# Splitting part of the mixer's input weights and the low-rank weights during the first feed-forward block, parking them in DRAM and fetching them back in the mixing stage

A Trainium2 kernel in Tile, reviewed for correctness before it was run.

## The reference

~~~python
import math
import jax, jax.numpy as jnp
from jax import lax
import numpy as np
D_MODEL = 2048
BATCH = 1
SEQ = 256
DEPTH = 1
DEC_BATCH = 8
DEC_SEQ = 1
PAST_LEN = 2048
PAGE_SIZE = 128
HEAD_DIM = 64
ATT_WIDTH = D_MODEL // 2
N_Q_HEADS = ATT_WIDTH // HEAD_DIM
N_KV_HEADS = 4
GQA_GROUP = N_Q_HEADS // N_KV_HEADS
KV_WIDTH = N_KV_HEADS * HEAD_DIM
RWKV_WIDTH = D_MODEL - ATT_WIDTH
RWKV_HEADS = RWKV_WIDTH // HEAD_DIM
WINDOW = 128
BLOCK = 128
N_BUCKETS = 32
MAX_DISTANCE = 128
DECAY_LORA = 64
AAA_LORA = 64
GATE_LORA = 128
D_FF = 5504
ATT_COLS = ATT_WIDTH + 2 * KV_WIDTH
SHIFT_COLS = 3 * RWKV_WIDTH + DECAY_LORA + AAA_LORA + GATE_LORA
IN_COLS = ATT_COLS + SHIFT_COLS
RMS_EPS = 1e-5
GN_EPS = 64e-5
FFN_RES = 0.5
kernel_name = "hymba_swa_sink_rwkv7_macaron_step"
def rmsnorm(x, g):
    xf = x.astype(jnp.float32)
    y = xf * lax.rsqrt(jnp.mean(xf * xf, axis=-1, keepdims=True) + RMS_EPS)
    return (y * g.astype(jnp.float32)).astype(x.dtype)
def swiglu(x, wg, wu, wd):
    return (jax.nn.silu(x @ wg) * (x @ wu)) @ wd
def t5_bucket(dist):
    n = jnp.maximum(dist, 0)
    max_exact = N_BUCKETS // 2
    nf = jnp.maximum(n, 1).astype(jnp.float32)
    large = max_exact + (jnp.log(nf / max_exact) / math.log(MAX_DISTANCE / max_exact)
                         * (N_BUCKETS - max_exact)).astype(jnp.int32)
    large = jnp.minimum(large, N_BUCKETS - 1)
    return jnp.where(n < max_exact, n, large)
def sink_attention(q, k, v, dist, valid, rel_bias, sinks):
    bias = rel_bias.astype(jnp.float32)[t5_bucket(dist)]
    bias = jnp.transpose(bias, (2, 0, 1)).reshape(N_KV_HEADS, GQA_GROUP, *dist.shape)
    s = jnp.einsum('...qhgd,...khd->...hgqk', q, k).astype(jnp.float32) * (HEAD_DIM ** -0.5) + bias
    s = jnp.where(valid[..., None, None, :, :], s, -jnp.inf)
    sink = sinks.astype(jnp.float32).reshape(N_KV_HEADS, GQA_GROUP)[:, :, None, None]
    m = jnp.maximum(jnp.max(s, axis=-1, keepdims=True), sink)
    p = jnp.exp(s - m)
    denom = jnp.sum(p, axis=-1, keepdims=True) + jnp.exp(sink - m)
    return jnp.einsum('...hgqk,...khd->...qhgd', (p / denom).astype(v.dtype), v)
def swa_prompt(q, k, v, rel_bias, sinks):
    B, S = q.shape[:2]
    nb = S // BLOCK
    qb = q.reshape(B, nb, BLOCK, N_KV_HEADS, GQA_GROUP, HEAD_DIM)
    pad = ((0, 0), (BLOCK, 0), (0, 0), (0, 0))
    kp = jnp.pad(k, pad).reshape(B, nb + 1, BLOCK, N_KV_HEADS, HEAD_DIM)
    vp = jnp.pad(v, pad).reshape(B, nb + 1, BLOCK, N_KV_HEADS, HEAD_DIM)
    kc = jnp.concatenate([kp[:, :-1], kp[:, 1:]], axis=2)
    vc = jnp.concatenate([vp[:, :-1], vp[:, 1:]], axis=2)
    qi = jnp.arange(BLOCK)[:, None]
    kj = jnp.arange(2 * BLOCK)[None, :]
    dist = BLOCK + qi - kj
    blk = jnp.arange(nb)[:, None, None]
    valid = (dist >= 0) & (dist <= WINDOW) & ((blk > 0) | (kj >= BLOCK))
    o = sink_attention(qb, kc, vc, dist, valid, rel_bias, sinks)
    L = min(WINDOW, S)
    return o.reshape(B, S, ATT_WIDTH), k[:, S - L:], v[:, S - L:]
def swa_decode(q, k, v, k_buf, v_buf, rel_bias, sinks):
    B, T = q.shape[:2]
    L = k_buf.shape[1]
    kc = jnp.concatenate([k_buf.astype(k.dtype), k], axis=1)
    vc = jnp.concatenate([v_buf.astype(v.dtype), v], axis=1)
    qi = jnp.arange(T)[:, None]
    kj = jnp.arange(L + T)[None, :]
    dist = L + qi - kj
    valid = (dist >= 0) & (dist <= WINDOW)
    o = sink_attention(q.reshape(B, T, N_KV_HEADS, GQA_GROUP, HEAD_DIM), kc, vc, dist, valid, rel_bias, sinks)
    return o.reshape(B, T, ATT_WIDTH), kc[:, -L:], vc[:, -L:]
def wkv_scan(S0, r, logw, k, v, kk, a):
    xs = tuple(jnp.swapaxes(t, 0, 1) for t in (r, logw, k, v, kk, a))
    def step(S, inp):
        r_t, lw_t, k_t, v_t, kk_t, a_t = inp
        sa = jnp.einsum('bhij,bhj->bhi', S, -kk_t)
        S = (S * jnp.exp(lw_t)[:, :, None, :] + sa[..., None] * (kk_t * a_t)[:, :, None, :]
             + v_t[..., None] * k_t[:, :, None, :])
        return S, jnp.einsum('bhij,bhj->bhi', S, r_t)
    S, ys = lax.scan(step, S0.astype(jnp.float32), xs)
    return S, jnp.swapaxes(ys, 0, 1)
def rwkv_time_mix(proj, shift0, wkv0, mu, w0, w2, a0, a2, g2, k_k, k_a, r_k, ln_w, ln_b):
    f32 = jnp.float32
    B, T = proj.shape[:2]
    prev = jnp.concatenate([shift0[:, None].astype(proj.dtype), proj[:, :-1]], axis=1)
    xm = (proj + mu * (prev - proj)).astype(f32)
    o1, o2, o3 = RWKV_WIDTH, 2 * RWKV_WIDTH, 3 * RWKV_WIDTH
    o4, o5 = o3 + DECAY_LORA, o3 + DECAY_LORA + AAA_LORA
    r, k, v = xm[..., :o1], xm[..., o1:o2], xm[..., o2:o3]
    wl, al, gl = xm[..., o3:o4], xm[..., o4:o5], xm[..., o5:]
    w = -jax.nn.softplus(-(w0.astype(f32) + jnp.tanh(wl) @ w2.astype(f32))) - 0.5
    logw = -jnp.exp(w)
    a = jax.nn.sigmoid(a0.astype(f32) + al @ a2.astype(f32))
    g = jax.nn.sigmoid(gl) @ g2.astype(f32)
    kk = k * k_k.astype(f32)
    k = k * (1.0 + (a - 1.0) * k_a.astype(f32))
    hs = lambda t: t.reshape(B, T, RWKV_HEADS, HEAD_DIM)
    r, logw, k, v, kk, a = hs(r), hs(logw), hs(k), hs(v), hs(kk), hs(a)
    kk = kk / jnp.maximum(jnp.sqrt(jnp.sum(kk * kk, axis=-1, keepdims=True)), 1e-12)
    S, y = wkv_scan(wkv0, r, logw, k, v, kk, a)
    mean = jnp.mean(y, axis=-1, keepdims=True)
    var = jnp.mean((y - mean) ** 2, axis=-1, keepdims=True)
    yn = ((y - mean) * lax.rsqrt(var + GN_EPS)).reshape(B, T, RWKV_WIDTH) * ln_w.astype(f32) + ln_b.astype(f32)
    bonus = jnp.sum(r * k * r_k.astype(f32), axis=-1, keepdims=True) * v
    out = (yn + bonus.reshape(B, T, RWKV_WIDTH)) * g
    return out, proj[:, -1], S
def trunk_layer(x, attend, shift0, wkv0, lp):
    (n1, f1g, f1u, f1d, nm, w_in, sinks, mu, w0, w2, a0, a2, g2,
     k_k, k_a, r_k, ln_w, ln_b, w_out, n2, f2g, f2u, f2d) = lp
    B, T = x.shape[:2]
    x = x + FFN_RES * swiglu(rmsnorm(x, n1), f1g, f1u, f1d)
    h = rmsnorm(x, nm)
    proj = h @ w_in
    q = proj[..., :ATT_WIDTH].reshape(B, T, N_Q_HEADS, HEAD_DIM)
    k = proj[..., ATT_WIDTH:ATT_WIDTH + KV_WIDTH].reshape(B, T, N_KV_HEADS, HEAD_DIM)
    v = proj[..., ATT_WIDTH + KV_WIDTH:ATT_COLS].reshape(B, T, N_KV_HEADS, HEAD_DIM)
    o_att, k_buf, v_buf = attend(q, k, v, sinks)
    o_rwkv, shift, S = rwkv_time_mix(proj[..., ATT_COLS:], shift0, wkv0, mu, w0, w2, a0, a2, g2,
                                     k_k, k_a, r_k, ln_w, ln_b)
    mixed = jnp.concatenate([o_att, o_rwkv.astype(o_att.dtype)], axis=-1)
    x = x + mixed @ w_out
    x = x + FFN_RES * swiglu(rmsnorm(x, n2), f2g, f2u, f2d)
    return x, k_buf, v_buf, S, shift
def setup_inputs(seed: int = 0) -> dict:
    key = jax.random.key(seed)
    ks = jax.random.split(key, 32)
    f32 = jnp.float32
    nrm = lambda k, shape, s: s * jax.random.normal(k, shape, f32)
    L_win = min(WINDOW, PAST_LEN)
    ramp = (jnp.arange(RWKV_WIDTH, dtype=f32) / (RWKV_WIDTH - 1)) ** 0.85
    return {
        "x_prompt": nrm(ks[0], (BATCH, SEQ, D_MODEL), 1.0),
        "x_sample": nrm(ks[1], (DEC_BATCH, DEC_SEQ, D_MODEL), 1.0),
        "cache_k": nrm(ks[2], (DEPTH, DEC_BATCH, L_win, N_KV_HEADS, HEAD_DIM), 1.0),
        "cache_v": nrm(ks[3], (DEPTH, DEC_BATCH, L_win, N_KV_HEADS, HEAD_DIM), 1.0),
        "state_wkv": nrm(ks[4], (DEPTH, DEC_BATCH, RWKV_HEADS, HEAD_DIM, HEAD_DIM), 0.5),
        "state_shift": nrm(ks[5], (DEPTH, DEC_BATCH, SHIFT_COLS), 1.0),
        "rel_bias": nrm(ks[6], (N_BUCKETS, N_Q_HEADS), 0.5),
        "ffn1_norm": 1.0 + nrm(ks[7], (DEPTH, D_MODEL), 0.02),
        "ffn1_w_gate": nrm(ks[8], (DEPTH, D_MODEL, D_FF), D_MODEL ** -0.5),
        "ffn1_w_up": nrm(ks[9], (DEPTH, D_MODEL, D_FF), D_MODEL ** -0.5),
        "ffn1_w_down": nrm(ks[10], (DEPTH, D_FF, D_MODEL), D_FF ** -0.5),
        "mix_norm": 1.0 + nrm(ks[11], (DEPTH, D_MODEL), 0.02),
        "w_in": nrm(ks[12], (DEPTH, D_MODEL, IN_COLS), D_MODEL ** -0.5),
        "attn_sinks": nrm(ks[13], (DEPTH, N_Q_HEADS), 0.5),
        "shift_mu": jax.random.uniform(ks[14], (DEPTH, SHIFT_COLS), f32),
        "decay_w0": -6.0 + 5.0 * ramp[None, :] + nrm(ks[15], (DEPTH, RWKV_WIDTH), 0.05),
        "decay_w2": nrm(ks[16], (DEPTH, DECAY_LORA, RWKV_WIDTH), 0.1 * DECAY_LORA ** -0.5),
        "aaa_a0": nrm(ks[17], (DEPTH, RWKV_WIDTH), 0.1),
        "aaa_a2": nrm(ks[18], (DEPTH, AAA_LORA, RWKV_WIDTH), AAA_LORA ** -0.5),
        "gate_g2": nrm(ks[19], (DEPTH, GATE_LORA, RWKV_WIDTH), GATE_LORA ** -0.5),
        "key_k": 0.85 + nrm(ks[20], (DEPTH, RWKV_WIDTH), 0.02),
        "key_a": 1.0 + nrm(ks[21], (DEPTH, RWKV_WIDTH), 0.02),
        "bonus_r_k": nrm(ks[22], (DEPTH, RWKV_HEADS, HEAD_DIM), 0.1),
        "ln_x_w": 1.0 + nrm(ks[23], (DEPTH, RWKV_WIDTH), 0.02),
        "ln_x_b": nrm(ks[24], (DEPTH, RWKV_WIDTH), 0.02),
        "w_out": nrm(ks[25], (DEPTH, D_MODEL, D_MODEL), D_MODEL ** -0.5),
        "ffn2_norm": 1.0 + nrm(ks[26], (DEPTH, D_MODEL), 0.02),
        "ffn2_w_gate": nrm(ks[27], (DEPTH, D_MODEL, D_FF), D_MODEL ** -0.5),
        "ffn2_w_up": nrm(ks[28], (DEPTH, D_MODEL, D_FF), D_MODEL ** -0.5),
        "ffn2_w_down": nrm(ks[29], (DEPTH, D_FF, D_MODEL), D_FF ** -0.5),
        "final_norm": 1.0 + nrm(ks[30], (D_MODEL,), 0.02),
    }
def reference(x_prompt, x_sample, cache_k, cache_v, state_wkv, state_shift, rel_bias,
              ffn1_norm, ffn1_w_gate, ffn1_w_up, ffn1_w_down, mix_norm, w_in, attn_sinks,
              shift_mu, decay_w0, decay_w2, aaa_a0, aaa_a2, gate_g2, key_k, key_a, bonus_r_k,
              ln_x_w, ln_x_b, w_out, ffn2_norm, ffn2_w_gate, ffn2_w_up, ffn2_w_down, final_norm):
    xp, xs = x_prompt, x_sample
    B = x_prompt.shape[0]
    kp_l, vp_l, sp_l, shp_l = [], [], [], []
    ks_l, vs_l, ss_l, shs_l = [], [], [], []
    for l in range(DEPTH):
        lp = (ffn1_norm[l], ffn1_w_gate[l], ffn1_w_up[l], ffn1_w_down[l], mix_norm[l], w_in[l],
              attn_sinks[l], shift_mu[l], decay_w0[l], decay_w2[l], aaa_a0[l], aaa_a2[l], gate_g2[l],
              key_k[l], key_a[l], bonus_r_k[l], ln_x_w[l], ln_x_b[l], w_out[l],
              ffn2_norm[l], ffn2_w_gate[l], ffn2_w_up[l], ffn2_w_down[l])
        shift0 = jnp.zeros((B, SHIFT_COLS), x_prompt.dtype)
        wkv0 = jnp.zeros((B, RWKV_HEADS, HEAD_DIM, HEAD_DIM), jnp.float32)
        xp, kp, vp, sp, shp = trunk_layer(
            xp, lambda q, k, v, s: swa_prompt(q, k, v, rel_bias, s), shift0, wkv0, lp)
        xs, kd, vd, sd, shd = trunk_layer(
            xs, lambda q, k, v, s, l=l: swa_decode(q, k, v, cache_k[l], cache_v[l], rel_bias, s),
            state_shift[l], state_wkv[l], lp)
        kp_l.append(kp); vp_l.append(vp); sp_l.append(sp); shp_l.append(shp)
        ks_l.append(kd); vs_l.append(vd); ss_l.append(sd); shs_l.append(shd)
    y_prompt = rmsnorm(xp, final_norm)
    y_sample = rmsnorm(xs, final_norm)
    new_k_prompt = jnp.stack(kp_l, 0)
    new_v_prompt = jnp.stack(vp_l, 0)
    new_wkv_prompt = jnp.stack(sp_l, 0)
    new_shift_prompt = jnp.stack(shp_l, 0)
    new_k_sample = jnp.stack(ks_l, 0)
    new_v_sample = jnp.stack(vs_l, 0)
    new_wkv_sample = jnp.stack(ss_l, 0)
    new_shift_sample = jnp.stack(shs_l, 0)
    return (y_prompt, y_sample, new_k_prompt, new_v_prompt, new_wkv_prompt, new_shift_prompt,
            new_k_sample, new_v_sample, new_wkv_sample, new_shift_sample)
_drawn_inputs = setup_inputs
def setup_inputs(seed=0):
    import zlib
    import numpy as np
    out = dict(_drawn_inputs(seed))
    spreads = {}
    factors = {'ffn1_norm': 4.411,
     'attn_sinks': 199.236,
     'decay_w2': 8.0,
     'key_k': 27.502,
     'ln_x_w': 39.762,
     'ln_x_b': 38.82,
     'ffn2_norm': 7.82,
     'final_norm': 20.67,
     'rel_bias': 24.164,
     'bonus_r_k': 3.372}
    for name, (base, spread) in spreads.items():
        noise = np.random.default_rng([zlib.crc32(name.encode()), seed]).standard_normal(out[name].shape)
        drawn = base * np.exp(spread * noise) if base else spread * noise
        out[name] = __import__('jax').numpy.asarray(drawn.astype(out[name].dtype))
    for name, factor in factors.items():
        out[name] = (out[name] * factor).astype(out[name].dtype)
    return out
~~~

## The kernel before

This version passed the check below.

Parts that the change does not touch are left out, as marked.

~~~python
import math
from contextlib import ExitStack, nullcontext
import numpy as np
import concourse.bass as bass
import concourse.tile as tile
from concourse import mybir
F32 = mybir.dt.float32
F32R = mybir.dt.float32r
AF = mybir.ActivationFunctionType
ALU = mybir.AluOpType
AX = mybir.AxisListType
P = 128
NP = 256
NB = 8
T = NP + NB
D = 2048
KD = 16
FF = 5504
NF = 43
NPAIR = 8
NSH = 26
NIN = 38
HALF = (slice(0, 64), slice(64, 128))
PARTS = [8, 7, 7, 7, 7, 7]
BATCH = [2, 2, 2, 2]
CH, NRAW, NHL = 4, 6, 4
NACC, NM = 3, 5
NH, NQ, NT, NLD = 16, 8, 16, 8
ROW = 320
NWARM = 11
NGM, NKR, NUV, NTT, NBT = 10, 5, 3, 2, 5
LAG = (8, 8, 5, 8)
P1 = (1, 3, 1, 1)
P2 = (2, 4, 1, 1)
TURN = 4
HOP = 3
NSTEP = 3
DWAIT = (11, 13, 13, 7)
PW = (2, 1, 3, 3, 9)
PZ = (2, 4, 2, 4)
PX = (1, 2, 1, 1)
DL = 2
XA = 3
ROWS = ((0, 96), (96, 96), (192, 72))
ALPHA = math.exp(-0.5)
LKV = 26
SEQ = [('b', 0), ('b', 1), ('b', 2), ('kv', 0), ('kv', 1), ('kv', 2), ('kv', 3), ('q', 0), ('q', 1), ('q', 2), ('q', 3), ('b', 3), ('q', 4), ('q', 5), ('q', 6), ('q', 7)]
PASS = [[0, 1, 2, 3], [8, 9, 10, 11, 12, 13, 14, 15], [4, 5, 6, 7]]
VG1, VGM, VG2, VGF = 0, 16, 32, 48
VMU, VKK, VKA, VA0, VW0, VRK, VLW, VLB, VSK, VSD = 64, 90, 98, 106, 114, 122, 130, 138, 146, 162
NVEC = 163
CID, CBO, CCM, CMK = 0, 128, 256, 384
def body(tc, I, O):
    nc = tc.nc
    V, A, G, TE, SP = nc.vector, nc.scalar, nc.gpsimd, nc.tensor, nc.sync
    cnt = [0]
    big = [None]
    def uid(s):
        cnt[0] += 1
        return f"{s}{cnt[0]}"
    def tt(e, out, a, b, op):
        return e.tensor_tensor(out=out, in0=a, in1=b, op=op)
    def stt(out, a, s, b, op0, op1):
        return V.scalar_tensor_tensor(out=out, in0=a, scalar=s, in1=b, op0=op0, op1=op1)
    def ts(e, out, a, s1, op0, s2=None, op1=None):
        k = {} if op1 is None else dict(op1=op1)
        e.tensor_scalar(out=out, in0=a, scalar1=s1, scalar2=s2, op0=op0, **k)
    def act(out, in_, f, **k):
        return A.activation(out=out, in_=in_, func=f, **k)
    def bc(ap, shape):
        return ap.broadcast_to(list(shape))
    def mm(out, lhsT, rhs, start=True, stop=True, **k):
        return TE.matmul(out, lhsT, rhs, start=start, stop=stop, **k)
    def behind(i):
        tc.add_manual_dep(i.ins, big[0].ins.name, mybir.DependencyInfo(mybir.DependencyClass.NoSync, mybir.DependencyReason.SCHED_ONLY))
        return i
    tasks = []
    def tick(hold=()):
        for g in list(tasks):
            if g not in hold and next(g, tasks) is tasks:
                tasks.remove(g)
    def drain(only, hold=()):
        while any(g in only for g in tasks):
            tick(hold)
    def spawn(g):
        tasks.append(g)
        return g
    def pause(n):
        for _ in range(n):
            yield
    with ExitStack() as ctx:
        cp = ctx.enter_context(tc.tile_pool(name="cp", bufs=1))
        sp = ctx.enter_context(tc.tile_pool(name="sp", bufs=1))
        wp = ctx.enter_context(tc.tile_pool(name="wp", bufs=1))
        pp = ctx.enter_context(tc.tile_pool(name="pp", bufs=1, space=bass.MemoryType.PSUM))
        dp = ctx.enter_context(tc.tile_pool(name="dp", bufs=1, space=bass.MemoryType.DRAM))
        cur = [None]
        def blk(tag, n, dt=F32):
            t = sp.tile([P, n * ROW + (16 if tag == "e" else 0)], dt, tag=tag, bufs=1, name=uid(tag))
            return [t[:, j * ROW:j * ROW + T] for j in range(n)]
        def pairs(*rows):
            return [(t[j], t[j - 1]) for t in rows for j in range(len(t) - 1, 0, -2)]
        def tmp(shape=(P, T), dt=F32):
            pool, n = cur[0]
            return pool.tile(list(shape), dt, tag="t", bufs=n, name=uid("t"))
        def acc():
            return pp.tile([P, 512], F32, tag="acc", bufs=NACC, name=uid("acc"))
        def mp():
            return pp.tile([P, 512], F32, tag="m", bufs=NM, name=uid("m"))
        def chunk(src, n, e, ahead=True):
            w = n * P
            with tc.high_priority() if ahead else nullcontext():
                raw = wp.tile([P, CH * P], F32, tag="raw", bufs=NRAW, name=uid("raw"))
                hi = wp.tile([P, CH * P], F32R, tag="hi", bufs=NHL, name=uid("hi"))
                lo = wp.tile([P, CH * P], F32R, tag="lo", bufs=NHL, name=uid("lo"))
                SP.dma_start(raw[:, :w], src)
                A.copy(hi[:, :w], raw[:, :w])
                tt(e, lo[:, :w], raw[:, :w], hi[:, :w].bitcast(F32), ALU.subtract)
            return hi, lo
        def gemm(ps, src, xs, step=None, rng=None, ahead=True, ready=None):
            n = len(xs)
            for k0 in range(0, n, CH):
                k1 = min(n, k0 + CH)
                if rng and k0 not in rng:
                    continue
                hi, lo = ready or chunk(src[:, k0 * P:k1 * P], k1 - k0, V, ahead)
                for k in range(k0, k1):
                    xh, xl = xs[k]
                    c = slice((k - k0) * P, (k - k0 + 1) * P)
                    mm(ps[:, :T], hi[:, c], xh, k == 0, False)
                    mm(ps[:, :T], hi[:, c], xl, False, False)
                    big[0] = mm(ps[:, :T], lo[:, c], xh, False, k == n - 1)
                if step:
                    step()
        vec = cp.tile([P, NVEC], F32, name="vec")
        C = cp.tile([P, 512], F32, name="C")
        ss = cp.tile([P, NSH, NB], F32, name="ss")
        ones = cp.tile([P, P], F32, name="ones")
        G.memset(ones, 1.0)
        eps = cp.tile([P, 2], F32, name="eps")
        G.memset(eps[:, 0:1], 1e-5)
# ... lines 142 to 148 left out
        class Norm:
            def __init__(self, col, to=None, sq=None, most=2, gains=None):
                self.gains = vec[:, col:col + KD] if gains is None else gains
                self.most, self.xs, self.sums = most, [], [[], []]
                self.to, self.sq, self.free = to, sq, []
            def split(self, x, pin=False):
                k = len(self.xs)
                g = self.gains[:, k:k + 1]
                hi, lo = self.to[k]
                keep = tc.keep_in_program_order if pin else lambda i: i
                ins = keep(act(hi, x, AF.Copy, scale=g))
                keep(stt(lo, x, g, hi.bitcast(F32), ALU.mult, ALU.subtract))
                self.xs.append((hi, lo))
                return ins
            def square(self, x, e=0, pin=False):
                if not (self.sums[0] or self.sums[1] or self.free):
                    self.free = list(self.sq)
                sq = self.free.pop(0)
                keep = tc.keep_in_program_order if pin else lambda i: i
                if e:
                    keep(tt(V, sq, x, x, ALU.mult))
                else:
                    keep(act(sq, x, AF.Square))
                self.sums[e].append(sq)
                if len(self.sums[e]) == self.most:
                    a, b, *c = self.sums[e]
                    keep(tt((G, V)[e], b, b, a, ALU.add))
                    self.sums[e] = [b, *c]
                    self.free.append(a)
            def rstd(self, r):
                ps = mp()
                p = self.sums[0] + self.sums[1]
                for i, q in enumerate(p):
                    mm(ps[:, :T], ones, q, i == 0, i == len(p) - 1)
                act(r, ps[:, :T], AF.Sqrt, scale=1.0 / D, bias=eps[:, 0:1])
                V.reciprocal(r, r)
                return r
        def early(pi):
            keep = tc.keep_in_program_order
            if pi == 1:
                keep(A.dma_start(vec, I["vec"]))
                keep(A.dma_start(C, I["cst"]))
                keep(A.dma_start(ss, I["shs"]))
        copies = [(n, c, b) for n, c in (("ks", "ck"), ("vs", "cv")) for b in range(NB)]
        def copy_one():
            n, c, b = copies.pop()
            tc.keep_in_program_order(A.dma_start(O[n][b, 0:127, :], I[c][b, 1:128, :]))
        lows = list(range(6))
        def low_one():
            q = lows.pop(0)
            for e, x in enumerate(chunk(I["low"][:, q * 512:(q + 1) * 512], CH, V)):
                A.dma_start(low[:, 2 * q:2 * q + 2, e], x.bitcast(F32).rearrange("p (k c) -> p k c", k=2))
        def hblock(nf):
            h = cur[0][0].tile([P, max(PARTS), 2, ROW], F32R, tag="h", bufs=2, name=uid("h"))
            return [(h[:, k, 1, :T], h[:, k, 0, :T]) for k in reversed(range(nf))]
        def ffn(nrm, xr, gu, dn, nxt, load, begin=None, side=None, ready=None, end=None):
            rstd = None
            f0 = 0
            for pi, nf in enumerate(PARTS):
                hs = hblock(nf)
                late = []
                if begin:
                    early(pi)
                first = pi == 0
                if first:
                    banks = [acc() for _ in range(NACC)] + [mp() for _ in range(NM)]
                    n0 = len(banks) // 2
                    for k in range(len(nrm.xs), CH):
                        at = load(k)
                    for k0 in range(0, KD, CH):
                        if begin and k0 + CH < KD:
                            begin(k0 // CH + 1)
                        xs = nrm.xs + [None] * (KD - len(nrm.xs))
                        for i, ps in enumerate(banks):
                            with tc.issue_after(at.ins) if begin and k0 == 0 < i else nullcontext():
                                gemm(ps, gu[i // 2, i % 2], xs, rng=(k0,), ahead=False, ready=ready)
                            ready = None
                            if i >= len(banks) - CH and k0 + CH < KD:
                                load(k0 + CH + i - len(banks) + CH)
                    for f in range(n0):
                        raw = [tmp(), tmp()]
                        V.tensor_copy(raw[0], banks[2 * f][:, :T])
                        A.copy(raw[1], banks[2 * f + 1][:, :T])
                        late.append((f, *raw))
                for f in range(f0 + n0 if first else f0, f0 + nf):
                    pgu = [acc(), acc()]
                    if first and f == n0:
                        sq = iter(range(KD))
                        def step():
                            for k in [x for _, x in zip(range(2), sq)]:
                                nrm.square(xr[k], k % 2, True)
                    else:
                        step = None
                    if begin and pi and copies:
                        copy_one()
                    if begin and pi > 2 and lows:
                        low_one()
                    if side and pi:
                        next(side, None)
                    for ps, w in zip(pgu, (gu[f, 0], gu[f, 1])):
                        gemm(ps, w, nrm.xs, step)
                    last = f == f0 + nf - 1
                    if rstd is None:
                        rstd = nrm.rstd(tmp())
                    late.append((f, *(x[:, :T] for x in pgu)))
                    now = [late.pop()]
                    for _ in range(len(late) if last else min(len(late), 2 if first and f == n0 + 1 else 1)):
                        now.append(late.pop(0))
                    for j, pg, pu in now:
                        E = V if last else G
                        g = tmp()
                        tt(V, g, pg, rstd, ALU.mult)
# ... lines 261 to 264 left out
                        tt(E, u, u, s, ALU.mult)
                        hi, lo = hs[j - f0]
                        A.copy(hi, u)
                        tt(E, lo, u, hi.bitcast(F32), ALU.subtract)
                if pi == len(PARTS) - 1:
                    nrm.xs = None
                for o in range(KD):
                    ps = acc()
                    gemm(ps, dn[o, :, f0 * P:(f0 + nf) * P], hs)
                    if end and pi == len(PARTS) - 1 and o == KD - 1:
                        end(ps, xr[o])
                        continue
                    stt(xr[o], ps[:, :T], 0.5, xr[o], ALU.mult, ALU.add)
                    if pi == len(PARTS) - 1:
                        nxt(o)
                f0 += nf
        def first_ffn(n2):
            def load(k0):
                return n1.split(xr[k0], True)
            def nxt(o):
                n2.split(xr[o])
                n2.square(xr[o])
                A.dma_start(xsp[o], xr[o])
            with tc.tile_pool(name="f1", bufs=1) as fp:
                cur[0] = (fp, NH)
                x0 = fp.tile([P, KD + T], F32, name="x0")
                A.dma_start(x0, I["x0"])
                n1 = Norm(VG1, pairs(*xs4), ob, gains=x0[:, 0:KD])
                xr = [x0[:, KD:]]
                at = load(0)
                with tc.issue_after(at.ins):
                    first = chunk(I["gu1"][0, 0][:, 0:CH * P], CH, V, False)
                for e, j0, j1 in ((A, 1, 2), (SP, 2, 4)):
                    xg = fp.tile([P, j1 - j0, T], F32, name=uid("x"))
                    e.dma_start(xg, I["xT"][:, j0:j1, :])
                    xr += [xg[:, j] for j in range(j1 - j0)]
                def more(q):
                    xg = fp.tile([P, 4, T], F32, tag="x", bufs=3, name=uid("x"))
                    tc.keep_in_program_order(A.dma_start(xg, I["xT"][:, q * 4:q * 4 + 4, :]))
                    xr.extend(xg[:, j] for j in range(4))
                ffn(n1, xr, I["gu1"], I["dn1"], nxt, load, more, None, first)
        def dec_state(fp, XR):
            n = 4
            keep = tc.keep_in_program_order
            shp = (P, n, 64)
            def bj(i):
                return bc(XR[:, i:i + 1, :], shp)
            for k in range(64 // n):
                r = slice(k * n, k * n + n)
                S, t1, t2 = (fp.tile(list(shp), F32, tag="sd", bufs=9, name=uid("sd")) for _ in range(3))
                SP.dma_start(S, I["st"][:, r, :])
                yield
                keep(tt(V, t1, bc(XR[:, 3, r].unsqueeze(2), shp), bj(4), ALU.mult))
                keep(tt(V, S, S, bj(1), ALU.mult))
                keep(tt(V, t2, bc(XR[:, 0, r].unsqueeze(2), shp), bj(2), ALU.mult))
                keep(tt(V, S, S, t2, ALU.subtract))
                keep(tt(V, S, S, t1, ALU.add))
                yield
                SP.dma_start(O["wkvs"][:, r, :], S)
        def mixing(n2, n3, XD, XR):
            with tc.tile_pool(name="mx", bufs=1) as mx:
                cur[0] = (mx, NT)
                return mixing_body(mx, n2, n3, XD, XR)
        def mixing_body(mx, n2, n3, XD, XR):
            def fix(shape, name):
                return mx.tile(list(shape), F32, name=name)
            def ring(shape, tag, bufs):
                return mx.tile(list(shape), F32, tag=tag, bufs=bufs, name=uid(tag))
            def load(src, shape):
                t = ring(shape, "ld", NLD)
                SP.dma_start(t, src)
                return t
            ident, bo, cm = C[:, CID:CID + P], C[:, CBO:CBO + P], C[:, CCM:CCM + P]
# ... lines 338 to 344 left out
            PJ = [fix((P, 268), f"pj{i}") for i in range(3)]
# ... lines 346 to 348 left out
            unit = fix((P, 32), "unit")
            for i in range(4):
                G.tensor_copy(unit[i * 32:i * 32 + 32, :], ident[i * 32:i * 32 + 32, i * 32:i * 32 + 32])
            half = vec[:, VKA:VKA + 24]
            ts(V, half, half, 0.5, ALU.mult)
            less = fix((P, 8), "less")
            ts(V, less, half[:, 0:8], -1.0, ALU.mult, 1.0, ALU.add)
            mu = vec[:, VMU:VMU + NSH]
            ts(V, nmu, mu, -1.0, ALU.mult, 1.0, ALU.add)
            tt(V, ss, ss, bc(mu.unsqueeze(2), (P, NSH, NB)), ALU.mult)
            qd = fix((P, 2, NB, 4), "qd")
            nbat = len(BATCH)
            scr = [dp.tile([BATCH[b] * 16, 1024], F32, tag=f"sa{b}", name=f"sa{b}") for b in range(nbat)]
            mixed = [None] * 16
            have = [False]
            def win(t):
                ps = acc()
                gemm(ps, I["win"][t], n2.xs, tick)
                if not have[0]:
                    n2.rstd(rs)
                    have[0] = True
                return ps
            def shifted(t, d):
                ps = win(t)
                pj = PJ[t % 3]
                with tc.high_priority():
                    tt(V, pj[:, 1:1 + T], ps[:, :T], rs, ALU.mult)
                G.tensor_copy(shc[:, t, :], pj[:, NP:NP + NB + 1])
                act(d[:, :NP], pj[:, 0:NP], AF.Copy, scale=vc(VMU + t))
                A.copy(d[:, NP:], ss[:, t, :])
                stt(d, pj[:, 1:1 + T], nmu[:, t:t + 1], d, ALU.mult, ALU.add)
                return d
            lor = blk("e", 2, F32R)
            gate = [mx.tile([P, T], F32R, name=f"gate{i}") for i in range(2)]
            def parts(src):
                return [load(src[:, e], (P, 256)).bitcast(F32R) for e in range(2)]
            class Batch:
                pass
            def c4(x):
                return x[:, :NP].rearrange("p (c t) -> p c t", c=4)
            def prep(p, bt, k, xrr, xk, xv):
                lw = parts(low[:, p])
                zp, ap = mp(), mp()
                for j, ps in enumerate((zp, ap)):
                    for i, w in enumerate(lw):
                        mm(ps[:, :T], w[:, j * P:(j + 1) * P], lor[j], i == 0, i == 1)
                sg, a = tmp(), tmp()
# ... lines 396 to 421 left out
                BK, KR = ring((P, 4, 3, 64), "bk", 2), ring((P, 3, 4, 64), "kr", NKR)
# ... lines 423 to 428 left out
                ts(G, XD[:, 6, p, :], kk[:, NP:T], 0.5, ALU.mult)
                for i, src in ((2, b), (3, xv), (4, kx), (5, xrr)):
                    G.tensor_copy(XD[:, i, p, :], src[:, NP:T])
                dq = rk[:, T:].rearrange("p (s b) -> p s b", s=2)
                tt(G, XD[:, 7, p, :], XD[:, 1, p, :], XD[:, 5, p, :], ALU.mult)
# ... lines 434 to 437 left out
                for e in range(2):
                    for h in range(2):
                        A.copy(bt.UV[HALF[1 - h], e:4:2, k, HALF[h]],
                               vp[HALF[e], :256].rearrange("p (c t) -> p c t", c=2)[:, :, HALF[h]])
                yield from pause(PW[2])
# ... lines 443 to 480 left out
                BT = ring((P, 4, P), "BT", NBT)
# ... lines 482 to 511 left out
            def chain(bt):
# ... lines 513 to 518 left out
                X = ring((ng * nr, 32, 32), "X", 1)
                Y = ring((ng * nr, nj, 32), "Xt", 1)
# ... lines 521 to 524 left out
                TT = ring((P, n * 4, 64), "TT", NTT)
# ... lines 526 to 537 left out
                YT = X[:, 0:nj, :]
                V.transpose(YT, Y)
                W, PT = ring((P, n, 3, 64), "W", 1), ring((P, n, 3, 64), "PT", 1)
                TN = PT.rearrange("p k c t -> p (k c t)")[:, :n * 128].rearrange("p (m t) -> p m t", t=32)
# ... lines 542 to 570 left out
                N = ring((P, n, 4, 64), "N", 1)
# ... lines 572 to 617 left out
                S = N[:, :, 0, :]
                for c in range(1, 4):
# ... lines 620 to 629 left out
                    S = Sn
# ... lines 631 to 693 left out
            kvn = [None] * 2
            def kvtask(w, p, xs):
                for h in range(2):
                    r = HALF[h]
# ... lines 698 to 772 left out
            def dec_scores(p):
# ... lines 774 to 779 left out
                for b in range(0, NB, 4):
# ... lines 781 to 785 left out
                    for j in range(4):
                        x = (b + j) * 4
                        for r in HALF:
                            mm(sv[r, :, x:x + 4], kcs[j // 2][:, j % 2, r], qb[:, b + j])
                A.copy(sd.rearrange("p (h x) -> p h x", h=2)[:, :, p * 32:p * 32 + 32], sv)
            def dec_attend(att, scores):
                while any(g in tasks for g in scores):
                    yield
                st = sd
# ... lines 795 to 800 left out
                for h in range(2):
                    r = HALF[h]
                    mm(s2[r, P:P + 1], pr[r], ones[r, 0:1])
                bd = load(I["bd"], (P, 129))
                s = tmp((P, 129))
                mxv = ring((P, 4), "mxv", 6)
# ... lines 807 to 814 left out
                pt = sd
                A.copy(pt, tp[:, 0:P])
                pn = mp()
                mm(pn[:, 0:P], ones, dg)
# ... lines 819 to 827 left out
                ov, pv = (x[:, :P].rearrange("p (h x) -> p h x", h=2) for x in (op, pt))
                cvs = [load(I["cv"][b], (P, 256)) for b in range(2)]
                yield
                for b in range(NB):
                    for p in range(2):
                        c0 = p * 32 + b * 4
                        for h in range(2):
                            mm(ov[HALF[h], h, c0:c0 + 4], cvs[0][:, p * P:(p + 1) * P][:, HALF[h]], pv[:, h, c0:c0 + 4])
                    cvs.pop(0)
                    if b + 2 < NB:
                        cvs.append(load(I["cv"][b + 2], (P, 256)))
                    if b % 2:
                        yield
                of = od.rearrange("p a b i -> p (a b i)")
                for h in range(2):
                    r = HALF[h]
                    tt(V, of[r], ov[r, h, :], of[r], ALU.add)
                odv[0] = od
            la = shifted(0, tmp())
            act(la[0:64, :], la[0:64, :], AF.Tanh)
            for r, x in zip(HALF, lor):
                A.copy(x[0:64], la[r])
                tt(V, x[64:128], la[r], x[0:64].bitcast(F32), ALU.subtract)
            sgl = shifted(1, tmp())
            act(sgl, sgl, AF.Tanh, scale=0.5)
            ts(G, sgl, sgl, 0.5, ALU.mult, 0.5, ALU.add)
            A.copy(gate[0], sgl)
            tt(V, gate[1], sgl, gate[0].bitcast(F32), ALU.subtract)
            bat, att, bts, scores = [], [], [], []
            for kind, i in SEQ:
                if kind == "b":
                    bt = newbatch(i)
                    for k in range(BATCH[i]):
                        p = bt.p0 + k
                        x = [shifted(2 + 3 * p + j, tmp()) for j in range(3)]
                        spawn(prep(p, bt, k, *x))
                    bat.append(spawn(chain(bt)))
                    bts.append(bt)
                    if len(bat) == len(BATCH):
                        A.dma_start(O["sh"], shc)
                elif kind == "kv":
                    w, p = i // 2, i % 2
                    ps = win(LKV + i)
                    if w:
                        xs = (tmp(),)
                        with tc.high_priority():
                            tt(V, xs[0], ps[:, :T], rs, ALU.mult)
                    else:
                        xs = (kvb[p],)
                        kT[p] = xs[0]
                        with tc.high_priority():
                            tt(V, xs[0], ps[:, :T], rs, ALU.mult)
                    spawn(kvtask(w, p, xs))
                else:
                    ps = win(LKV + 4 + i)
                    q = ob[i]
                    with tc.high_priority():
                        stt(q, ps[:, :T], 0.125, rs, ALU.mult, ALU.mult)
                    att.append(spawn(attend(i, q)))
                    if i % 4 == 3:
                        scores.append(spawn(dec_scores(i // 4)))
                    if len(att) == 8:
                        att.append(spawn(dec_attend(list(att), scores)))
            n2.xs = None
            xr = blk("x1", 8) + blk("x0", 8)
            for o in range(XA):
                SP.dma_start(xr[o], xsp[o])
            def split(i, to):
                hi, lo = to
                n = T if i < 8 else NP
                A.copy(hi[:, :n], mixed[i][:, :n])
                tt((G, V)[i % 2], lo[:, :n], mixed[i][:, :n], hi[:, :n].bitcast(F32), ALU.subtract)
                mixed[i] = (hi, lo)
            def need(ks):
                return [g for i, g in enumerate(bat) if any(k // 2 == i for k in ks)] + (att[:8] if max(ks) > 7 else [])
            k0 = 0
            late = []
            more = blk("e", 2, F32R)
            n3.to = pairs(blk("y", 8, F32R))
            for pi, ks in enumerate(PASS):
                drain(need(ks))
                if ks[0] > 7:
                    late.append(blk("kv", 6, F32R))
                to = pairs(*(late + [xs4[1], more] if ks[0] > 7 else xs4[:1]))
                with tc.high_priority():
                    for k, t in zip(ks, to):
                        split(k, t)
                if ks[0] > 7:
                    drain(att)
                    with tc.high_priority():
                        for k in ks:
                            hi, lo = mixed[k]
                            src = odv[0][:, (k - 8) // 4, :, k % 4]
                            A.copy(hi[:, NP:], src)
                            tt((G, V)[k % 2], lo[:, NP:], src, hi[:, NP:].bitcast(F32), ALU.subtract)
                for o in range(KD):
                    if not pi and o + XA < KD:
                        behind(SP.dma_start(xr[o + XA], xsp[o + XA]))
                    ps = acc()
                    gemm(ps, I["wout"][o, :, k0 * P:(k0 + len(ks)) * P], [mixed[k] for k in ks], tick)
                    with tc.high_priority():
                        tt(V, xr[o], ps[:, :T], xr[o], ALU.add)
                    if pi == len(PASS) - 1 and o < CH:
                        n3.split(xr[o])
                for k in ks:
                    mixed[k] = None
                k0 += len(ks)
            drain(list(tasks))
            n3.to += pairs(blk("o", 8, F32R), *late, xs4[1], more)
            return xr
        def second_ffn(n3, xr, XR):
            fin = Norm(VGF, most=3)
            def load(k):
                if k >= CH:
                    n3.split(xr[k], True)
            with tc.tile_pool(name="f2", bufs=1) as fp:
                cur[0] = (fp, NH)
                ys = [fp.tile([P, 4, T], F32, tag="y", bufs=4, name=uid("y")) for _ in range(4)]
                rt = fp.tile([P, 48], F32, name="rt")
                sq = fp.tile([P, NQ, T], F32, name="sq")
                n3.sq = fin.sq = [sq[:, j] for j in range(NQ)]
                def nxt(o):
                    fin.square(xr[o])
                    if o == 0:
                        act(rt[:, 7:8], fin.sums[0][0][:, 0:1], AF.Sqrt)
                    act(ys[o // 4][:, o % 4], xr[o], AF.Copy, scale=vc(VGF + o))
                def last(ps, x):
                    a, b = slice(0, 176), slice(176, T)
                    q = fin.free.pop(0)
                    u, w = fin.sums[0]
                    tt(G, w, w, u, ALU.add)
# ... lines 959 to 963 left out
                    act(ys[3][:, 3], x, AF.Copy, scale=vc(VGF + KD - 1))
                side = dec_state(fp, XR)
                ffn(n3, xr, I["gu2"], I["dn2"], nxt, load, None, side, end=last)
                assert next(side, side) is side
                p, ident = fin.sums[0], C[:, CID:CID + P]
                assert len(p) == 2
                sm, rp, again = mp(), mp(), acc()
                turn, keep = [mp(), acc(), mp()], tc.keep_in_program_order
                todo = [(j, o) for j in range(3) for o in range(4)]
                def sums(i):
                    for j, (c, n) in enumerate(ROWS):
                        keep(mm(sm[0:n, j:j + 1], p[i][:, c:c + n], ones[:, 0:1], i + j == 0, i == 1, skip_group_check=True))
                def turns(k):
                    for _ in range(k):
                        j, o = todo.pop(0)
                        c, n = ROWS[j]
                        keep(TE.transpose(turn[j][0:n, o * P:o * P + P], ys[2][:, o, c:c + n], ident))
                def spread(to):
                    for j, (c, n) in enumerate(ROWS):
                        keep(TE.transpose(to[:, c:c + n], bc(rt[0:n, j:j + 1], (n, P)), ident[0:n, 0:n]))
                sums(0)
                turns(5)
# ... lines 986 to 989 left out
                yt = fp.tile([P, 3, 512], F32, name="yt")
# ... lines 991 to 994 left out
                turns(3)
                ends = [(rt[0:n, j:j + 1], turn[j][0:n, :], yt[0:n, j], O["yt"][c:c + n]) for j, (c, n) in enumerate(ROWS)]
                r, x, y, o = ends[0]
                act(y, x, AF.Copy, scale=r)
                SP.dma_start(o, y)
                r, x, y, o = ends[1]
                ts(V, y, x, r, ALU.mult)
                SP.dma_start(o, y)
                A.copy(rb, again[:, :T])
                r, x, y, o = ends[2]
                act(y, x, AF.Copy, scale=r)
                A.dma_start(o, y)
                for e, q, o, n, r in ((V, SP, 0, 1, rp[:, :T]), (V, A, 1, 3, rp[:, :T]), (G, SP, 4, 4, rb), (V, A, 12, 4, rp[:, :T])):
                    y = ys[o // 4][:, o % 4:o % 4 + n]
                    tt(e, y, y, bc(r.unsqueeze(1), (P, n, T)), ALU.mult)
                    d = min(o, 8)
                    q.dma_start(O["yT"][:, d:d + n, :], y)
        low = dp.tile([P, NPAIR + len(BATCH), 2, 256], F32, tag="low", name="low")
        xsp = [dp.tile([P, T], F32, tag=f"xsp{o}", name=f"xsp{o}") for o in range(KD)]
        xs4 = [blk(f"x{i}", 8, F32R) for i in (3, 2, 1, 0)]
        kvb, ob, yb = blk("kv", 6), blk("o", 8), blk("y", 8)
        n2, n3 = Norm(VGM, pairs(*xs4), ob), Norm(VG2)
        first_ffn(n2)
        with tc.tile_pool(name="dx", bufs=1) as dx:
            XD = dx.tile([P, 8, NPAIR, NB], F32, name="XD")
            XR = dx.tile([P, 5, 64], F32, name="XR")
            second_ffn(n3, mixing(n2, n3, XD, XR), XR)
OUTS = dict(yT=(P, 12, T), yt=(T, 512), kp=(2, P, P), vp=(2, P, P), ks=(NB, P, 256), vs=(NB, P, 256),
            wkvp=(NPAIR, P, 64), wkvs=(P, 64, 64), sh=(P, NSH, NB + 1))
def _sources():
    att, o = 1536, []
    t = lambda s: np.arange(s, s + P)
    o += [t(att + 3072), t(att + 3200)]
    for p in range(8):
        o += [t(att + j * 1024 + p * P) for j in range(3)]
    o += [t(1024), t(1152), t(1280), t(1408)]
    for q in range(8):
        o.append(_qcols(q))
    return np.concatenate(o)
def _qcols(t):
# ... lines 1035 to 1040 left out
def layout(i):
# ... lines 1042 to 1044 left out
    for n in (1, 2):
        f = lambda w: w.reshape(KD, P, NF, P).transpose(2, 1, 0, 3).reshape(NF, P, D)
        a[f"gu{n}"] = c(np.stack([f(i[f"ffn{n}_w_gate"][0]), f(i[f"ffn{n}_w_up"][0])], 1))
        a[f"dn{n}"] = c(i[f"ffn{n}_w_down"][0].reshape(NF, P, KD, P).transpose(2, 1, 0, 3).reshape(KD, P, FF))
    a["x0"] = c(np.concatenate([i["ffn1_norm"][0].reshape(KD, P).T, a["xT"][:, 0]], 1))
    cols = _sources()
    a["win"] = c(i["w_in"][0][:, cols].reshape(KD, P, NIN, P).transpose(2, 1, 0, 3).reshape(NIN, P, D))
    rows = np.concatenate([1024 + k * P + np.arange(P) if k < 8 else _qcols(k - 8) for ks in PASS for k in ks])
    a["wout"] = c(i["w_out"][0][rows].reshape(KD, P, KD, P).transpose(2, 1, 0, 3).reshape(KD, P, D))
    v = lambda x: x.reshape(-1, P).T
# ... lines 1055 to 1067 left out
    w2, a2 = (i[n][0].reshape(64, 8, P) for n in ("decay_w2", "aaa_a2"))
    low = np.stack([np.concatenate([x, x], 0) for x in (w2, a2)], 2).reshape(P, 2 * 8 * P)
    a["low"] = c(np.concatenate([low, i["gate_g2"][0]], 1))
    bk = _buckets()
    dist = P + np.arange(P)[:, None] - np.arange(2 * P)[None, :]
# ... lines 1073 to 1093 left out
def kernel(**inputs):
# ... lines 1095 to 1098 left out
    I = {k: nc.dram_tensor("in_" + k, v.shape, mybir.dt.from_np(v.dtype), kind="ExternalInput").ap()
         for k, v in arrays.items()}
    O = {k: nc.dram_tensor("out_" + k, s, F32, kind="ExternalOutput").ap() for k, s in OUTS.items()}
# ... lines 1102 to 1106 left out
~~~

## The change

The mixing stage is loaded with ScalarE and VectorE work, so the change moves some hi/lo weight splitting into the first feed-forward block. A generator, `split_early`, loads the last 512 columns of 21 `win` tiles and the six `low` pieces, splits them, and stores both halves in the DRAM tiles `kept` and `low`. In the mixer, `fetch` brings each prepared pair back one tile ahead, into two alternating halves of the idle "o" block, and `gemm` uses that pair for its final chunk. The query rows get a fresh "o" block once the last prepared tile has been consumed.

~~~diff
--- before.py
+++ after.py
@@ -43,8 +43,9 @@
 XA = 3
 ROWS = ((0, 96), (96, 96), (192, 72))
 ALPHA = math.exp(-0.5)
 LKV = 26
+AHEAD = [*range(3, 20), *range(26, 30)]
 SEQ = [('b', 0), ('b', 1), ('b', 2), ('kv', 0), ('kv', 1), ('kv', 2), ('kv', 3), ('q', 0), ('q', 1), ('q', 2), ('q', 3), ('b', 3), ('q', 4), ('q', 5), ('q', 6), ('q', 7)]
 PASS = [[0, 1, 2, 3], [8, 9, 10, 11, 12, 13, 14, 15], [4, 5, 6, 7]]
 VG1, VGM, VG2, VGF = 0, 16, 32, 48
 VMU, VKK, VKA, VA0, VW0, VRK, VLW, VLB, VSK, VSD = 64, 90, 98, 106, 114, 122, 130, 138, 146, 162
@@ -116,15 +117,15 @@
                 SP.dma_start(raw[:, :w], src)
                 A.copy(hi[:, :w], raw[:, :w])
                 tt(e, lo[:, :w], raw[:, :w], hi[:, :w].bitcast(F32), ALU.subtract)
             return hi, lo
-        def gemm(ps, src, xs, step=None, rng=None, ahead=True, ready=None):
+        def gemm(ps, src, xs, step=None, rng=None, ahead=True, ready=None, kept=None):
             n = len(xs)
             for k0 in range(0, n, CH):
                 k1 = min(n, k0 + CH)
                 if rng and k0 not in rng:
                     continue
-                hi, lo = ready or chunk(src[:, k0 * P:k1 * P], k1 - k0, V, ahead)
+                hi, lo = kept if kept and k1 == n else ready or chunk(src[:, k0 * P:k1 * P], k1 - k0, V, ahead)
                 for k in range(k0, k1):
                     xh, xl = xs[k]
                     c = slice((k - k0) * P, (k - k0 + 1) * P)
                     mm(ps[:, :T], hi[:, c], xh, k == 0, False)
@@ -192,13 +193,8 @@
         copies = [(n, c, b) for n, c in (("ks", "ck"), ("vs", "cv")) for b in range(NB)]
         def copy_one():
             n, c, b = copies.pop()
             tc.keep_in_program_order(A.dma_start(O[n][b, 0:127, :], I[c][b, 1:128, :]))
-        lows = list(range(6))
-        def low_one():
-            q = lows.pop(0)
-            for e, x in enumerate(chunk(I["low"][:, q * 512:(q + 1) * 512], CH, V)):
-                A.dma_start(low[:, 2 * q:2 * q + 2, e], x.bitcast(F32).rearrange("p (k c) -> p k c", k=2))
         def hblock(nf):
             h = cur[0][0].tile([P, max(PARTS), 2, ROW], F32R, tag="h", bufs=2, name=uid("h"))
             return [(h[:, k, 1, :T], h[:, k, 0, :T]) for k in reversed(range(nf))]
         def ffn(nrm, xr, gu, dn, nxt, load, begin=None, side=None, ready=None, end=None):
@@ -240,10 +236,8 @@
                     else:
                         step = None
                     if begin and pi and copies:
                         copy_one()
-                    if begin and pi > 2 and lows:
-                        low_one()
                     if side and pi:
                         next(side, None)
                     for ps, w in zip(pgu, (gu[f, 0], gu[f, 1])):
                         gemm(ps, w, nrm.xs, step)
@@ -277,8 +271,29 @@
                     stt(xr[o], ps[:, :T], 0.5, xr[o], ALU.mult, ALU.add)
                     if pi == len(PARTS) - 1:
                         nxt(o)
                 f0 += nf
+        def split_early(fp):
+            todo = [(I["win"][t][:, 12 * P:], [kept[i, :, e] for e in range(2)]) for i, t in enumerate(AHEAD)]
+            todo = [(I["low"][:, q * 512:(q + 1) * 512], [low[:, 2 * q:2 * q + 2, e] for e in range(2)]) for q in range(6)] + todo
+            raw, parts = [], []
+            while todo or raw or parts:
+                if parts:
+                    to, both = parts.pop()
+                    for d, x in zip(to, both):
+                        SP.dma_start(d, x.bitcast(F32) if len(d.shape) == 2 else x.bitcast(F32).rearrange("p (k c) -> p k c", k=2))
+                if raw:
+                    to, x = raw.pop()
+                    hi, lo = (fp.tile([P, CH * P], F32R, tag=n, bufs=2, name=uid(n)) for n in ("eh", "el"))
+                    A.copy(hi, x)
+                    tt(V, lo, x, hi.bitcast(F32), ALU.subtract)
+                    parts.append((to, (hi, lo)))
+                if todo:
+                    src, to = todo.pop(0)
+                    x = fp.tile([P, CH * P], F32, tag="er", bufs=2, name=uid("er"))
+                    SP.dma_start(x, src)
+                    raw.append((to, x))
+                yield
         def first_ffn(n2):
             def load(k0):
                 return n1.split(xr[k0], True)
             def nxt(o):
@@ -301,9 +316,11 @@
                 def more(q):
                     xg = fp.tile([P, 4, T], F32, tag="x", bufs=3, name=uid("x"))
                     tc.keep_in_program_order(A.dma_start(xg, I["xT"][:, q * 4:q * 4 + 4, :]))
                     xr.extend(xg[:, j] for j in range(4))
-                ffn(n1, xr, I["gu1"], I["dn1"], nxt, load, more, None, first)
+                side = split_early(fp)
+                ffn(n1, xr, I["gu1"], I["dn1"], nxt, load, more, side, first)
+                assert next(side, side) is side
         def dec_state(fp, XR):
             n = 4
             keep = tc.keep_in_program_order
             shp = (P, n, 64)
@@ -360,11 +377,23 @@
             nbat = len(BATCH)
             scr = [dp.tile([BATCH[b] * 16, 1024], F32, tag=f"sa{b}", name=f"sa{b}") for b in range(nbat)]
             mixed = [None] * 16
             have = [False]
+            early = {}
+            def fetch(i):
+                if i >= len(AHEAD):
+                    return
+                if not early:
+                    early[None] = sp.tile([P, 8 * ROW], F32, tag="o", bufs=1, name=uid("o"))
+                x = early[None][:, i % 2 * 8 * P:(i % 2 + 1) * 8 * P]
+                with tc.high_priority():
+                    SP.dma_start(x.rearrange("p (e c) -> p e c", e=2), kept[i])
+                early[AHEAD[i]] = [x[:, e * CH * P:(e + 1) * CH * P].bitcast(F32R) for e in range(2)]
             def win(t):
                 ps = acc()
-                gemm(ps, I["win"][t], n2.xs, tick)
+                if t + 1 == AHEAD[0] or t in AHEAD:
+                    fetch(AHEAD.index(t) + 1 if t in AHEAD else 0)
+                gemm(ps, I["win"][t], n2.xs, tick, kept=early.get(t))
                 if not have[0]:
                     n2.rstd(rs)
                     have[0] = True
                 return ps
@@ -853,8 +882,9 @@
             ts(G, sgl, sgl, 0.5, ALU.mult, 0.5, ALU.add)
             A.copy(gate[0], sgl)
             tt(V, gate[1], sgl, gate[0].bitcast(F32), ALU.subtract)
             bat, att, bts, scores = [], [], [], []
+            ob = None
             for kind, i in SEQ:
                 if kind == "b":
                     bt = newbatch(i)
                     for k in range(BATCH[i]):
@@ -879,8 +909,9 @@
                             tt(V, xs[0], ps[:, :T], rs, ALU.mult)
                     spawn(kvtask(w, p, xs))
                 else:
                     ps = win(LKV + 4 + i)
+                    ob = ob or blk("o", 8)
                     q = ob[i]
                     with tc.high_priority():
                         stt(q, ps[:, :T], 0.125, rs, ALU.mult, ALU.mult)
                     att.append(spawn(attend(i, q)))
@@ -1009,8 +1040,9 @@
                     tt(e, y, y, bc(r.unsqueeze(1), (P, n, T)), ALU.mult)
                     d = min(o, 8)
                     q.dma_start(O["yT"][:, d:d + n, :], y)
         low = dp.tile([P, NPAIR + len(BATCH), 2, 256], F32, tag="low", name="low")
+        kept = dp.tile([len(AHEAD), P, 2, CH * P], F32, tag="kept", name="kept")
         xsp = [dp.tile([P, T], F32, tag=f"xsp{o}", name=f"xsp{o}") for o in range(KD)]
         xs4 = [blk(f"x{i}", 8, F32R) for i in (3, 2, 1, 0)]
         kvb, ob, yb = blk("kv", 6), blk("o", 8), blk("y", 8)
         n2, n3 = Norm(VGM, pairs(*xs4), ob), Norm(VG2)
~~~

## The check

The check is the build for the chip, then a run in the instruction-level simulator with its race detector on. The run must end, and the outputs must be finite and agree with the reference within bounds. The ways it can end:

A. it passes
B. a data race: two accesses to the same memory (SBUF, PSUM or DRAM) that nothing orders, a PSUM bank conflict among them
C. a semaphore race: a wait that different increments can meet, or an increment or clear that is not ordered with a wait and can change what the wait sees
D. deadlock or hang: instructions wait on each other for ever, whether the build finds the cycle, the simulator stops, or the run times out
E. NaN or inf turns up in an output or on the way
F. wrong values: finite, but they differ from the reference by more than the check allows
G. a read of memory that was never written or still holds another tile's data, or an access out of bounds
H. the build refuses the kernel: no space, an operand or instruction that the hardware rules do not allow, or a check of the builder such as low-precision accumulation
I. the chip stops the program with an error

## The review, before the run

**The "o" slot (one buffer, four tiles in turn).** This is the place that deserves the least trust.
- The outer `ob` holds the squares of `n1` and `n2`. Its last visible reader is `n2.rstd(rs)`, called inside the first `win`, t=0.
- The staging tile is first written by `fetch(0)` at t=2, through `t + 1 == AHEAD[0]`. Its last reader is the gemm of t=29.
- `SEQ` gives t = 2..19, then 26..29, and only then the first query, t=30. `ob = ob or blk("o", 8)` runs after that `win(30)`, and its first write is the `stt` into `q`.
- The last tile is `blk("o", 8, F32R)`, created after `drain(list(tasks))`.
- Each tile's accesses end in program order before the next tile's first write, so the single slot makes no cycle.

**Scoping.** `ob = None` makes `ob` local to `mixing_body`. Any elided direct use above that line would fail at build. The visible code uses it only for `q = ob[i]`, and a nested task started after the first query sees the new list. The local `early = {}` hides the function `early(pi)` only inside `mixing_body`; `ffn` keeps the outer one.

**Staging halves.** Index i uses half `i % 2`, 1024 floats each, so 2048 of 2560. In `win` for index i, `fetch(i+1)` overwrites the half of index i-1, whose gemm is already traced, so Tile orders the write after those matmuls. The gemm then reads the other half. At t=29 the index is 20, and `fetch(21)` returns. Tiles 20–25 and 30–37 get `None` from `early.get(t)`.

**Generator count.** There are 6 + 21 = 27 items in a three-step pipeline, so 29 yields. `if side and pi` gives 5 × 7 = 35 calls. The generator is exhausted, the assertion holds, and all of `low` and `kept` is written.

**Slots in `split_early`.** At trip k, item k-2 is stored, k-1 is split and k is loaded. "er" has two live tiles. The "eh"/"el" pair of k-3 was stored on trip k-1 before k-1's pair is allocated on trip k. Two buffers suffice. SP may stall on a store, but its order follows dependencies.

**DRAM ordering.** `kept` and `low` are pool tiles, written and read by tracked DMAs. The reads therefore wait for the writes, as `xsp` and the old `low` did.

**Shapes and layout.**
- `I["win"][t][:, 12 * P:]` is [128, 512], exactly the k0=12 chunk of a 16-step gemm.
- `k1 == n` holds only there, and `hi[:, c]` counts from 0 within the chunk.
- `kept[i, :, e]` is two-dimensional and takes the plain store; the `low` slices are three-dimensional and take the rearranged one.
- `kept[i]`, [128, 2, 512], matches `"p (e c) -> p e c"`.

**Dtypes.** Both ends of each DMA are F32, so the SP queue does no cast; the Trainium skill, "DMA: Bandwidth & Descriptors", ties casts to the GpSimd path. Loading F32 and bitcasting to F32R for a matmul already occurs in `parts`.

**Numerics.** The split is the same `A.copy` plus VectorE subtract as in `chunk`. A DRAM round trip preserves the bits, and accumulation order is unchanged.

**Space.** The new tags add 3 × 2 × 2 KiB = 12 KiB to pool `f1`, giving about 87 KB: t 16.9, h 41.0, x tiles 17.0, new 12.3. Pool `f2` has about 99 KB visible, and it already fitted beside the same outer pools plus `dx`. The staging tile has the size of the existing "o" block.

**PSUM and semaphores.** Bank use, start/stop flags and tags are untouched. Tile generates all waits.

Residual doubt sits in the elided lines (a use of `ob`) and in integer indexing of the first dimension of a DRAM tile.

A 0.87, B 0.02, C 0.01, D 0.03, E 0.01, F 0.02, G 0.01, H 0.03, I 0.00

Forecast: A

## The result

The version passed the check.

## An earlier try

An earlier version of this change deadlocked:

~~~text
DeadlockException: Deadlock detected!
Tile x13002_15957 (needed by I-15959, InstDMACopy from kernel.py::924) is waiting for a slot of tag 'x1' of pool 'sp' (bufs=1); all of that tag's slots are held by x14_110.
Tile TT2983_15874 (needed by I-15875, InstMemset from kernel.py::555) is waiting for a slot of tag 'TT' of pool 'mx' (bufs=2); all of that tag's slots are held by TT2411_12678, TT2584_13697.
Tile ld2742_14485 (needed by I-14486, InstDMACopy from kernel.py::352) is waiting for a slot of tag 'ld' of pool 'mx' (bufs=8); all of that tag's slots are held by ld2611_13864, ld2612_13866, ld2637_13993, ld2638_13995, ld2674_14164, ld2675_14166, ld2722_14408, ld2723_14410.
Tile o2605_13823 (needed by I-13824, InstTensorScalarPtr from kernel.py::65) is waiting for a slot of tag 'o' of pool 'sp' (bufs=1); all of that tag's slots are held by o2081_10873.
Tile acc2667_14135 (needed by I-14142, InstMatmult from kernel.py::74) is waiting for a slot of tag 'acc' of pool 'pp' (bufs=3); all of that tag's slots are held by acc2591_13739, acc2606_13825, acc2632_13954.
[cut]
~~~

From that version to this one:

~~~diff
--- before.py
+++ after.py
@@ -38,19 +38,19 @@
 DWAIT = (11, 13, 13, 7)
 PW = (2, 1, 3, 3, 9)
 PZ = (2, 4, 2, 4)
 PX = (1, 2, 1, 1)
 DL = 2
 XA = 3
 ROWS = ((0, 96), (96, 96), (192, 72))
 ALPHA = math.exp(-0.5)
 LKV = 26
-AHEAD = range(3, 30)
+AHEAD = [*range(3, 20), *range(26, 30)]
 SEQ = [('b', 0), ('b', 1), ('b', 2), ('kv', 0), ('kv', 1), ('kv', 2), ('kv', 3), ('q', 0), ('q', 1), ('q', 2), ('q', 3), ('b', 3), ('q', 4), ('q', 5), ('q', 6), ('q', 7)]
 PASS = [[0, 1, 2, 3], [8, 9, 10, 11, 12, 13, 14, 15], [4, 5, 6, 7]]
 VG1, VGM, VG2, VGF = 0, 16, 32, 48
 VMU, VKK, VKA, VA0, VW0, VRK, VLW, VLB, VSK, VSD = 64, 90, 98, 106, 114, 122, 130, 138, 146, 162
 NVEC = 163
 CID, CBO, CCM, CMK = 0, 128, 256, 384
 def body(tc, I, O):
     nc = tc.nc
     V, A, G, TE, SP = nc.vector, nc.scalar, nc.gpsimd, nc.tensor, nc.sync
@@ -267,19 +267,19 @@
                     gemm(ps, dn[o, :, f0 * P:(f0 + nf) * P], hs)
                     if end and pi == len(PARTS) - 1 and o == KD - 1:
                         end(ps, xr[o])
                         continue
                     stt(xr[o], ps[:, :T], 0.5, xr[o], ALU.mult, ALU.add)
                     if pi == len(PARTS) - 1:
                         nxt(o)
                 f0 += nf
         def split_early(fp):
-            todo = [(I["win"][t][:, 12 * P:], [kept[t - AHEAD[0], :, e] for e in range(2)]) for t in AHEAD]
+            todo = [(I["win"][t][:, 12 * P:], [kept[i, :, e] for e in range(2)]) for i, t in enumerate(AHEAD)]
             todo = [(I["low"][:, q * 512:(q + 1) * 512], [low[:, 2 * q:2 * q + 2, e] for e in range(2)]) for q in range(6)] + todo
             raw, parts = [], []
             while todo or raw or parts:
                 if parts:
                     to, both = parts.pop()
                     for d, x in zip(to, both):
                         SP.dma_start(d, x.bitcast(F32) if len(d.shape) == 2 else x.bitcast(F32).rearrange("p (k c) -> p k c", k=2))
                 if raw:
                     to, x = raw.pop()
@@ -373,30 +373,31 @@
             mu = vec[:, VMU:VMU + NSH]
             ts(V, nmu, mu, -1.0, ALU.mult, 1.0, ALU.add)
             tt(V, ss, ss, bc(mu.unsqueeze(2), (P, NSH, NB)), ALU.mult)
             qd = fix((P, 2, NB, 4), "qd")
             nbat = len(BATCH)
             scr = [dp.tile([BATCH[b] * 16, 1024], F32, tag=f"sa{b}", name=f"sa{b}") for b in range(nbat)]
             mixed = [None] * 16
             have = [False]
             early = {}
-            def fetch(t):
-                if t not in AHEAD:
+            def fetch(i):
+                if i >= len(AHEAD):
                     return
                 if not early:
                     early[None] = sp.tile([P, 8 * ROW], F32, tag="o", bufs=1, name=uid("o"))
-                x = early[None][:, t % 2 * 8 * P:(t % 2 + 1) * 8 * P]
+                x = early[None][:, i % 2 * 8 * P:(i % 2 + 1) * 8 * P]
                 with tc.high_priority():
-                    SP.dma_start(x.rearrange("p (e c) -> p e c", e=2), kept[t - AHEAD[0]])
-                early[t] = [x[:, e * CH * P:(e + 1) * CH * P].bitcast(F32R) for e in range(2)]
+                    SP.dma_start(x.rearrange("p (e c) -> p e c", e=2), kept[i])
+                early[AHEAD[i]] = [x[:, e * CH * P:(e + 1) * CH * P].bitcast(F32R) for e in range(2)]
             def win(t):
                 ps = acc()
-                fetch(t + 1)
+                if t + 1 == AHEAD[0] or t in AHEAD:
+                    fetch(AHEAD.index(t) + 1 if t in AHEAD else 0)
                 gemm(ps, I["win"][t], n2.xs, tick, kept=early.get(t))
                 if not have[0]:
                     n2.rstd(rs)
                     have[0] = True
                 return ps
             def shifted(t, d):
                 ps = win(t)
                 pj = PJ[t % 3]
                 with tc.high_priority():
~~~

## Which parts matter

Each of these was run through the same check:

- the change without its part at lines 196 to 245 (from `lows = list(range(6))`) of the kernel before: passed the check
- the change without its part at lines 281 to 305 (from `def first_ffn(n2):`) of the kernel before: produced NaN or inf ("NonfiniteError: low_90 has 32768 nan elements, 100%")

## Why

**One slot for tag "o", four tiles in turn.** This is the riskiest place, and the earlier try decides it. The tag has `bufs=1`. In code order its tiles are:
- the outer `ob`, which holds squares and is last visibly read by `n2.rstd(rs)` in the first `win`;
- the staging tile, first written by the fetch in `win(2)`;
- the query block, first written by the `stt` into `q` after `win(30)`;
- the block appended to `n3.to` after `drain(list(tasks))`.

`SEQ` runs t = 2..19, then 26..29, then 30..33, then 20..25 (batch 3), then 34..37. With `AHEAD = [*range(3, 20), *range(26, 30)]`, the last read of the staging tile is the gemm of t=29. That precedes the first query write, so the staging tile ends before its successor begins.

The earlier try had `AHEAD = range(3, 30)`. Batch 3, which comes after the first four queries, then also used the staging tile. The build reported o2605, needed by an InstTensorScalarPtr, waiting for the slot held by o2081.

In code order, o2081 is the staging tile, first written in `win(2)`. o2605 is the query block, first written after `win(30)`. The holder's last reads, the gemms of t = 20..25, stand after the waiter's first write.

Those gemms need "acc" banks, and banks of one tag are first written in code order. The report shows all three "acc" slots held and acc2667 waiting. acc2606_13825 is numbered directly after the waiting I-13824, so it is the bank of t=31. By count, and if no elided task takes an "acc" bank, the three held banks are t = 30..32. Their `stt` writes go to the waiting query block, which closes the cycle.

**Which half holds which tile.** Halves alternate by list position, `i % 2`, and `fetch(i+1)` runs in the `win` that consumes position i. Position 16 is t=19 and position 17 is t=26, so the jump in t does not matter.

The earlier try chose the half by `t % 2`. There `win(19)` put tile 20 in half 0, and `win(27)` then put tile 28 in the same half. The gemm of t=20 would have used tile 28's weights. The deadlock came first, so this was not run.

**Everything in DRAM is written before it is read.** `split_early` handles 6 + 21 = 27 items in 29 yields. `if side and pi` makes 5 × 7 = 35 calls, and the assertion after `ffn` checks exhaustion. Leaving out the part that defines and starts the generator gave "low_90 has 32768 nan elements, 100%". Unwritten `low` is therefore seen as NaN, and the passing run did write what it read. That message names only `low`. For `kept` the argument is the same poisoning plus the pass.

**Two writers of `low`.** With `low_one` left in place the check passed. Both paths compute the same split, so writing it twice changed no value. The removal saves work and is not needed for correctness.

**Substitution in `gemm`.** `kept and k1 == n` holds only for k0=12, and the stored columns are `12 * P:`. Storing another column range would have paired the wrong weights with `xs[12:16]` (not run).

**Name scope.** `ob = ob or blk("o", 8)` makes `ob` local to `mixing_body`. Without `ob = None` that line would read an unbound name and tracing would stop (not run).

The evidence does not settle how close the SBUF budget is, nor whether the change saves time.

## On a chip

The fetches read DRAM bytes that earlier DMAs on the same SP queue wrote; the Trainium skill, "DMA: Bandwidth & Descriptors", says that neither queue nor engine orders such a pair and that only a wait for the full completion increment does. The pass with the race detector rests on the waits that were generated, and no chip run is shown. Whether the moved splitting makes the kernel faster rests on nothing shown.

## The review in hindsight

The forecast was right. The deciding step was laying out the trips from `SEQ`, "t = 2..19, then 26..29, and only then the first query, t=30", and concluding that "Each tile's accesses end in program order before the next tile's first write". The earlier try fails exactly where that sentence stops being true.

One link is loose. The review notes elsewhere that "Tiles 20–25 and 30–37 get `None`", but does not say that the absence of 20–25 from `AHEAD` is what keeps the slot order free of a cycle. Its remark that `ob = None` makes the name local is true but incomplete: the later `ob = ob or blk("o", 8)` would do that by itself, and `ob = None` is also what keeps that line from reading an unbound name. Neither point changes the outcome.

## What to carry to other kernels

When a single-slot tag is lent to a new tile, list every access of the borrower and of the next owner in the order in which the code issues them, not in index order. A borrower with even one read after the next owner's first write can deadlock: it does when that read needs something, such as an "acc" bank, that work waiting for the slot holds, as in the `range(3, 30)` version. When work moves to an earlier stage that parks results in DRAM, count the generator's trips against the calls that drive it: with the generator left out, the consumer read NaN.
